# A change to a kernel

A Trainium2 kernel in raw Bass for eight cores. Each change is traced through the code before it is run; then its result is given, and at the end why.

## The inputs

From the reference program:

~~~python
D_MODEL = 1024
BATCH = 1
SEQ = 512
DEPTH = 1
RWKV_HEAD_DIM = 64
RWKV_WIDTH = D_MODEL // 2
RWKV_HEADS = RWKV_WIDTH // RWKV_HEAD_DIM
RWKV_DECAY_LORA = 64
RWKV_AAA_LORA = 64
RWKV_GATE_LORA = 128
RWKV_LN_EPS = 64e-5
HGRN_HEAD_DIM = 128
HGRN_WIDTH = D_MODEL // 2
HGRN_HEADS = HGRN_WIDTH // HGRN_HEAD_DIM
HGRN_VALUE_DIM = HGRN_WIDTH // HGRN_HEADS
HGRN_CHUNK = 64
F_FLOOR = 1e-30
MLA_HEADS = 8
MLA_Q_RANK = D_MODEL // 4
MLA_KV_RANK = D_MODEL // 8
MLA_NOPE_DIM = 64
MLA_ROPE_DIM = 32
MLA_V_DIM = 64
MLA_WIDTH = MLA_HEADS * MLA_V_DIM
MLA_SCALE = (MLA_NOPE_DIM + MLA_ROPE_DIM) ** -0.5
Q_BLOCK = 128
ROPE_THETA = 10000.0
NEG_BIG = -1e30
N_BRANCHES = 3
D_FF = 2816
CONV_WIDTH = 3
NORM_EPS = 1e-6
RW_SIZES = (RWKV_WIDTH, RWKV_WIDTH, RWKV_WIDTH, RWKV_DECAY_LORA, RWKV_AAA_LORA, RWKV_GATE_LORA)
HG_SIZES = (HGRN_WIDTH, HGRN_WIDTH, HGRN_WIDTH, HGRN_WIDTH)
MLA_SIZES = (MLA_Q_RANK, MLA_KV_RANK, MLA_ROPE_DIM)
RW_COLS = sum(RW_SIZES)
~~~

The reference program's inputs, by name, type and shape, before any split over the cores:

~~~text
x: float32 [1, 512, 1024]
c: float32 [1, 1024]
positions: int32 [1, 512]
ada_w: float32 [1, 1024, 6144]
ada_b: float32 [1, 6144]
w_in: float32 [1, 1024, 7328]
rwkv_mu: float32 [1, 1792]
rwkv_w0: float32 [1, 512]
rwkv_w2: float32 [1, 64, 512]
rwkv_a0: float32 [1, 512]
rwkv_a2: float32 [1, 64, 512]
rwkv_g2: float32 [1, 128, 512]
rwkv_k_k: float32 [1, 512]
rwkv_k_a: float32 [1, 512]
rwkv_r_k: float32 [1, 8, 64]
rwkv_ln_w: float32 [1, 512]
rwkv_ln_b: float32 [1, 512]
hgrn_lb: float32 [1, 512]
hgrn_norm_w: float32 [1, 128]
mla_q_norm_w: float32 [1, 256]
mla_w_uq: float32 [1, 256, 768]
mla_kv_norm_w: float32 [1, 128]
mla_w_ukv: float32 [1, 128, 1024]
branch_proj_a: float32 [1, 512, 1024]
branch_proj_b: float32 [1, 512, 1024]
branch_proj_c: float32 [1, 512, 1024]
w_out: float32 [1, 1024, 1024]
ffn_w_up: float32 [1, 1024, 5632]
ffn_conv_w: float32 [1, 3, 5632]
ffn_conv_b: float32 [1, 5632]
ffn_w_down: float32 [1, 2816, 1024]
final_norm_w: float32 [1024]
~~~

## The kernel

This version passes the check below. Parts that the changes do not touch are left out, as marked.

~~~python
from contextlib import ExitStack
import numpy as np
import concourse.bass as bass
from concourse import mybir
F32 = mybir.dt.float32
F32R = mybir.dt.float32r
I32 = mybir.dt.int32
ALU = mybir.AluOpType
ACT = mybir.ActivationFunctionType
AX = mybir.AxisListType
CORES = 8
P = 128
T = 512
D = 1024
KD = D // P
FF = 2816
NF = FF // P
W = P
W0 = T - W
OWN = T // CORES
# ... lines 21 to 26 stand in the diff
CHUNKS = T // CH
HG = 4
ML = 8
NOPE, ROPE = 64, 32
QK = NOPE + ROPE
MLA_SCALE = QK ** -0.5
NORM_EPS, RWKV_EPS = 1e-6, 64e-5
RW_COL, HG_COL, ML_COL, GATE_COL = 0, 1792, 3840, 4256
# ... lines 35 to 40 left out
def make_constants():
# ... lines 42 to 47 left out
    for n in (2, 4, 8, 16, 32):
        first = [x for x in range(CH) if (x // n) % 2 == 0]
        levels.append(np.array([[float((tt % CH // (2 * n) == x // (2 * n)) and (tt // n) % 2 == 1) for x in first]
                                for tt in range(P)], np.float32))
    c["level"] = np.concatenate(levels, 1)
# ... lines 53 to 61 stand in the diff
    hg = []
    for n in (1, 2, 4, 8, 16, 32, 64):
        second = [x for x in range(P) if (x // n) % 2 == 1]
        hg.append(np.array([[int((ss // (2 * n) == x // (2 * n)) and (ss // n) % 2 == 0) for x in second]
                            for ss in range(P)], np.int32))
    c = {k: c[k] for k in ("ident", "ones", *c)}
# ... lines 68 to 73 left out
def plan(a):
    groups, tiles = [], []
    kt = lambda w: w.rearrange("(k p) n -> p k n", p=P)
    ada, win, wo = kt(a["ada_w"][0]), kt(a["w_in"][0]), kt(a["w_out"][0])
    up, down = kt(a["ffn_w_up"][0]), kt(a["ffn_w_down"][0])
    proj = [kt(a[f"branch_proj_{b}"][0]) for b in "abc"]
# ... lines 80 to 91 left out
    for c0, names in ((1536, (12, 13)), (512, (4, 5)), (768, (6, 7)), (0, (0, 1)), (256, (2, 3)), (1024, (8, 9)),
                      (1280, (10, 11))):
        g = group("in", [(win[:, :, c0:c0 + 256], 0, 256)], KD, 256)
        tiles += [("rw_window" if x == 13 or x < 4 else "rw", x, g, (P * m, P * m + P)) for m, x in enumerate(names)]
    def gate(i):
        tiles.append(("gate", i, halves_of_k(win, GATE_COL + 512 * i, 512), (0, 512)))
# ... lines 98 to 100 left out
        tiles.append(("ada", g, g, (0, 256)))
# ... lines 102 to 105 left out
            tiles.append(("mod", g, g, (0, 256)))
# ... lines 107 to 124 left out
    tiles.append(("cq", 0, g, (0, P)))
    one_mod()
    tiles.append(("cq", 1, g, (P, 2 * P)))
    c0 = ML_COL + 256
    g = group("in", [(win[:, :, c0:c0 + 160], 0, 160), (win[:, :, c0 + 144:c0 + 160], 160, 16),
                        (win[:, :, c0 + 128:c0 + 144], 176, 16)], KD, 192)
    tiles.extend([("ckv", 0, g, (0, P)), ("kr", 0, g, (P, 192))])
# ... lines 132 to 134 left out
        for half in range(2):
            g = group("raw", [(proj[b][:, :, 512 * half:512 * (half + 1)], 0, 512)], 4, 512)
            tiles.append(("proj", 2 * b + half, g, (0, 512)))
    for half in range(2):
# ... lines 139 to 143 left out
        tiles.append(("up", t, g - 1, (0, 512)))
# ... lines 145 to 147 left out
def trunk(nc, a, out):
    groups, tiles = plan(a)
    ctx = ExitStack()
    with ctx:
        def sb(name, shape, dt=F32, c=ctx):
            return c.enter_context(nc.sbuf_tensor(name, shape, dt))
        sems = {}
        def sem(name):
            if name not in sems:
                sems[name] = ctx.enter_context(nc.semaphore(name))
            return sems[name]
# ... lines 159 to 166 left out
        late = sb("late", [P, 24, T])
        const = sb("const", [P, CONST_F.shape[1]])
        consti = sb("consti", [P, 7, CH], I32)
        vec = sb("vec", [P, V_ROWS])
        convv = sb("convv", [P, 2, 88])
        mod = sb("mod", [P, 48])
        condw = sb("condw", [P, KD, 32])
        small = sb("small", [P, 96])
# ... lines 175 to 182 stand in the diff
        ps = [banks[:, b, :] for b in range(8)]
        def cst(name):
            lo, hi = CONST_AT[name]
            return const[:, lo:hi]
        ident = cst("ident")
        ones = cst("ones")
        heads = cst("heads")
        def col(row, n=1):
            return vec[:, row:row + n]
        def flat(v):
# ... lines 193 to 199 stand in the diff
        LAST = small[:, 32:40]
        HALO_VALID = small[:, 64:65]
        xtok = flat(arena[:, 0:8, :]).rearrange("p (a d) -> p a d", a=4)
# ... lines 203 to 211 left out
        K, V, DEC, AA, KK = (arena[:, 4 * i:4 * i + 4, :] for i in range(5))
        R, YV = four(20), four(21)
# ... lines 214 to 217 left out
        LORA, LW = arena[:, 28, :], arena[:, 29, :]
        TM = arena[:, 28, :].rearrange("p (h q t) -> p h q t", h=2, q=PAIRS)
# ... lines 220 to 228 left out
        QT, GL = ar_space[:, 1280:1408], ar_space[:, 1408:1536]
# ... lines 230 to 234 left out
        HZ, HV, HQ, HOG = K, AA, four(16), four(22)
# ... lines 236 to 241 left out
        HVT = arena[:, 30:34, :].rearrange("p h (c t) -> p h c t", c=4)
        HKT = flat(arena[:, 34:37, :]).rearrange("p (h c t) -> p h c t", h=HG, c=3)
# ... lines 244 to 246 left out
        SUF = flat(arena[:, 41:44, :]).rearrange("p (h t) -> p h t", h=HG)
# ... lines 248 to 255 left out
        SIN, COS, ANG, RED = (PAD[:, i, :] for i in range(4))
        KHD, VM = late[:, 0:8, :], late[:, 8:12, :]
# ... lines 258 to 272 stand in the diff
        units = [i for i, t in enumerate(tiles) if t[0] in ("rw", "f", "i", "ckv", "kr")]
        unit_of = {i: u for u, i in enumerate(units)}
        ada_no = {g: n for n, g in enumerate([g for g, x in enumerate(groups) if x[0] == "ada"])}
        G_TAIL = next(t[2] for t in tiles if t[0] == "out")
        G_UP = next(t[2] for t in tiles if t[0] == "up")
# ... lines 278 to 286 left out
        for i, (kind, arg, g, cols) in enumerate(tiles):
# ... lines 288 to 312 left out
        for i, (kind, arg, g, cols) in enumerate(tiles):
            last_tile[g] = i if kind != "mod" else last_tile[g]
# ... lines 315 to 323 left out
        def by_k(g):
            nk, n = groups[g][2], groups[g][3]
            return slot[g][:, 0:nk * n].rearrange("p (k n) -> p k n", k=nk)
        def split_part(buf, u, i):
            m0, m1 = tiles[i][3]
            return buf[:, u % 2, 0:KD * (m1 - m0)].rearrange("p (k n) -> p k n", k=KD)
# ... lines 330 to 342 stand in the diff
        unit_pair = {units[u]: units[u - 1] for u in range(1, len(units)) if tiles[units[u]][2] == tiles[units[u - 1]][2]}
        first_step = {}
        for n, (i, k, _) in enumerate(FILL):
            first_step.setdefault(i, first_step.get(unit_pair.get(i), n))
# ... lines 347 to 351 left out
        def _(sp):
            rows = [("ada_b", V_ADA, 48), ("rwkv_mu", V_MU, 14), ("rwkv_w0", V_W0, 4), ("rwkv_a0", V_A0, 4),
# ... lines 354 to 356 left out
            def load(g):
                kind, parts, nk, n = groups[g]
                if reuse.get(g):
                    sp.wait_ge(sem(reuse[g][0]), reuse[g][1])
                for src, off, w in parts:
                    sp.dma_start(by_k(g)[:, :, off:off + w], src).then_inc(sem(landed[g][0]), 16)
            early = MOD_ORDER
            for name, r0, n in rows:
                sp.dma_start(vrows[r0:r0 + n, :], a[name].rearrange("(r p) -> r p", p=P)).then_inc(sem("ld_vec"), 16)
            cw = a["ffn_conv_w"].rearrange("(r p) -> r p", p=P)
            sp.dma_start(crow[0:88, 0, :], cw[0:88, :]).then_inc(sem("ld_vec"), 16)
            sp.dma_start(crow[0:44, 1, :], cw[88:132, :]).then_inc(sem("ld_vec"), 16)
            sp.dma_start(crow[44:88, 1, :], a["ffn_conv_b"].rearrange("(r p) -> r p", p=P)).then_inc(sem("ld_vec"), 16)
            sp.dma_start(VROW, a["valid"].rearrange("(o t) -> o t", o=1)).then_inc(sem("ld_valid"), 16)
# ... lines 371 to 376 left out
            for g in early[2:] + list(range(len(MOD_ORDER), len(groups))):
                load(g)
                if g == g_of("rw", 4):
                    sp.wait_ge(sem("mod_row"), 1)
                    sp.dma_start(LW[0:64, :], a["rwkv_w2"][0]).then_inc(sem("ld_lora"), 16)
                    sp.dma_start(LW[64:128, :], a["rwkv_a2"][0]).then_inc(sem("ld_lora"), 16)
                    sp.dma_start(const[:, 2 * P:], a["const_f"][:, 2 * P:]).then_inc(sem("ld_const"), 16)
                if g == g_of("rw_window", 2):
# ... lines 385 to 392 stand in the diff
                if g == g_of("gate", 0) + 1:
                    sp.wait_ge(sem("hg_tail"), HG)
                    for k in range(2):
                        sp.dma_start(by_head(WUQ[:, k, :], NOPE), uq[:, k, :, 0:NOPE]).then_inc(sem("ld_mla"), 16)
                    sp.dma_start(by_head(WUK, NOPE), ukv[:, :, 0:NOPE]).then_inc(sem("ld_mla"), 16)
                    sp.dma_start(by_head(WUV, NOPE), ukv[:, :, NOPE:P]).then_inc(sem("ld_mla"), 16)
                    for k in range(2):
# ... lines 400 to 413 stand in the diff
                for i in (i for i in units if tiles[i][2] == g):
                    u = unit_of[i]
# ... lines 416 to 435 left out
        def _(pe):
            def tile_bank(i):
# ... lines 438 to 443 stand in the diff
                    strip = slice(32 * (k % 4), 32 * (k % 4) + 32)
                    q = pe.matmul(o[strip, 0:256], condw[:, k, :], by_k(g)[:, k, :], start=k < 4, stop=k >= 4)
                return q
            def products(i, k0, k1, o):
                kind, arg, g, (m0, m1) = tiles[i]
                depth = DEPTH.get(kind, KD)
                if i in unit_of:
                    u = unit_of[i]
                    hi, lo = split_part(whi, u, i), split_part(wlo, u, i)
                    if k0 == 0:
                        pe.wait_ge(sem(lowered(u)[0]), lowered(u)[1])
                    o = o[0:m1 - m0, :]
                    for k in range(k0, k1):
                        if i == 0:
                            pe.wait_ge(sem("h_split"), k + 1)
                        pe.matmul(o, hi[:, k, :], hhi[:, k, :], start=k == 0, stop=False)
                        pe.matmul(o, hi[:, k, :], hlo[:, k, :], start=False, stop=False)
                        q = pe.matmul(o, lo[:, k, :], hhi[:, k, :], start=False, stop=k == depth - 1)
                elif kind in ("rw_window", "q", "o", "cq"):
                    t0 = 0 if kind == "rw_window" else HALO
                    if k0 == 0:
                        pe.wait_ge(sem(landed[g][0]), landed[g][1])
                        pe.wait_ge(sem("h_window"), 1)
                    for k in range(k0, k1):
                        q = pe.matmul(o[:, 0:HALO + W - t0], by_k(g)[:, k, m0:m1], hwin[:, k, t0:], start=k == 0, stop=k == depth - 1)
                elif kind == "ada":
                    q = row_sums(g, o)
                elif kind == "mod":
                    pe.wait_ge(*freed(tile_at["ada", g]))
                    row = sums[:, ada_no[g] % 2, :]
                    if 12 <= ada_no[g] < 20:
# ... lines 475 to 491 stand in the diff
                    q.then_inc(sem("tile_ready"), 1)
            taken, point_no, bank = [0], [0], [None]
            def point():
                n = done_steps[point_no[0]]
                point_no[0] += 1
                for i, k0, k1 in FILL[taken[0]:n]:
                    if k0 == 0:
                        bank[0] = tile_bank(i)
                        if tiles[i][0] == "proj":
                            pe.wait_ge(sem(("rw_out", "hg_out", "oc_copied")[tiles[i][1] // 2]), (1, 1, ML)[tiles[i][1] // 2])
# ... lines 502 to 507 left out
            pe.transpose(ps[6][:, 256:344], crow[0:88, 1, :], ident[0:88, 0:88]).then_inc(sem("vec_in_psum"), 1)
            pe.wait_ge(sem("ld_valid"), 16)
            pe.matmul(ps[7], ones[0:1, :], VROW, start=True, stop=True).then_inc(sem("vec_in_psum"), 1)
# ... lines 511 to 569 left out
            for j in range(RW_TILES):
# ... lines 571 to 615 left out
                for l, n in enumerate((2, 4, 8, 16, 32)):
                    for p in range(PAIRS):
                        for h in range(2):
                            for c in range(2):
                                first = TM[half_of(c), h, p, :].rearrange("p (b w n) -> p b w n", w=2, n=n)[:, :, 0, :]
# ... lines 621 to 664 left out
                for p in range(PAIRS):
                    for part in range(3):
                        for h in range(2):
                            for c in range(2):
                                rows, hs, b = half_of(c), half_of(h), ps[4 + c]
# ... lines 670 to 705 left out
            def hgrn_turn(n):
# ... lines 707 to 715 left out
                src, chunks = (HV, 4) if n < HG else (SUF, 3)
# ... lines 717 to 798 left out
            pe.wait_ge(sem("rope_keys"), ML - 1)
# ... lines 800 to 817 left out
            for h in range(ML):
                turn_probs(h)
                if h + 2 < ML:
                    score(h + 2)
                point()
                if h:
# ... lines 824 to 857 stand in the diff
            for t in range(NF // 2):
                g = G_DOWN + t
                pe.wait_ge(sem(landed[g][0]), landed[g][1])
# ... lines 861 to 869 stand in the diff
            def link(ins):
                steps[0] += 1
                ins.then_inc(sem("act_chain"), 1)
                act.wait_ge(sem("act_chain"), steps[0])
            staged = [0]
            N_UNITS_RW = sum(i < N_RW for i in units) + 2
            def stage(upto):
                while staged[0] <= min(upto, len(units) - 1):
# ... lines 878 to 884 left out
                    act.activation(split_part(whi, u, i), by_k(g)[:, :, m0:m1], ACT.Copy).then_inc(sem("w_hi"), 1)
# ... lines 886 to 892 left out
            def read_out(i):
                kind, arg = tiles[i][0], tiles[i][1]
# ... lines 895 to 898 left out
                if kind == "ada":
                    act.activation(sums[:, ada_no[arg] % 2, :], b[:, 0:256], ACT.Copy).then_inc(sem(f"bank_free{i % 2}"), 1)
                    return
                if kind == "f" or kind == "i":
                    act.wait_ge(sem("rw_hats"), arg + 1)
                    q = act.activation((HZ if kind == "f" else HV)[:, arg, :], b, ACT.Copy)
                elif kind == "q" or kind == "o":
# ... lines 906 to 912 stand in the diff
                elif kind == "ckv":
                    act.wait_ge(sem("bonus_ready"), 1)
                    q = act.activation(CKV, b, ACT.Copy)
                else:
                    act.activation(KR[0:32, :], b[0:32, :], ACT.Copy)
# ... lines 918 to 939 left out
            act.activation(LAST, col(V_C, 8), ACT.Sigmoid).then_inc(sem("small_read"), 1)
            act.wait_ge(sem("small_set"), 1)
            act.activation(X_ROOT, X_SQ, ACT.Sqrt, bias=EPS, scale=1.0 / D).then_inc(sem("small_read"), 1)
            act.wait_ge(sem("vec_in_psum"), 2)
            act.activation(VALID, ps[7], ACT.Copy).then_inc(sem("small_read"), 1)
# ... lines 945 to 990 left out
            for j in range(RW_TILES):
# ... lines 992 to 995 left out
                def turned(l):
# ... lines 997 to 1040 left out
            def hgrn_token_major(n):
                act.wait_ge(sem("hg_tok_turned"), n + 1)
                h, src = n % HG, ps[3 + 2 * (n % 2)]
                dst, src = (HVT[:, h, :, :], src) if n < HG else (HKT[:, h, :, :], src[:, 0:3 * P])
# ... lines 1045 to 1055 left out
                    act.wait_ge(*freed(tile_at["cq", 0]))
                    act.wait_ge(*freed(tile_at["cq", 1]))
# ... lines 1058 to 1066 left out
                    act.wait_ge(*freed(tile_at["ckv", 0]))
# ... lines 1068 to 1084 left out
            act.activation(HSCR.rearrange("p a t -> p (a t)"), ps[5], ACT.Sqrt, bias=EPS, scale=1.0 / P).then_inc(sem("hg_rooted"), 1)
# ... lines 1086 to 1090 left out
            for t in range(4):
                act.wait_ge(sem("vm_done"), t + 1)
                act.activation(VM[:, t, :], ps[7 - t % 2], ACT.Copy).then_inc(sem("vm_copied"), 1)
            act.wait_ge(sem("rope_key"), 1)
            for h in range(POOL_KEYS, ML):
                act.activation(KHD[NOPE:QK, h, :], KHD[NOPE:QK, 0, :], ACT.Copy).then_inc(sem("rope_keys"), 1)
            point()
            point()
            def prob(h):
# ... lines 1100 to 1102 left out
                act.activation(PRB[:, h % 2, :], ps[2 + h % 2], ACT.Exp, bias=small[:, 48 + h % 2:49 + h % 2],
                               scale=MLA_SCALE, accum_out=small[:, 50 + h % 2:51 + h % 2]).then_inc(sem("prob"), 1)
# ... lines 1105 to 1107 left out
            for h in range(ML):
# ... lines 1109 to 1111 left out
                act.activation(PT[:, h % 2, :], ps[4 + h % 2], ACT.Copy).then_inc(sem("pt_copied"), 1)
                point()
# ... lines 1114 to 1136 stand in the diff
                    act.wait_ge(sem("glu_ready"), t - 1)
                act.activation(SIG[t % 2], TAP[3 * (t % 2)][:, 2:4, :], ACT.Sigmoid).then_inc(sem("gate_sig"), 1)
            for t in range(UP_TILES):
                i = tile_at["up", t]
# ... lines 1141 to 1147 stand in the diff
            gate_sigmoid(UP_TILES - 1)
# ... lines 1149 to 1160 stand in the diff
            def link(ins):
                steps[0] += 1
                ins.then_inc(sem("dve_chain"), 1)
                dve.wait_ge(sem("dve_chain"), steps[0])
            mul, add, sub = ALU.mult, ALU.add, ALU.subtract
            read_to, point_no = [N_RW], [0]
            def read_out(i):
                kind, arg, g, _ = tiles[i]
                b = ps[i % 2]
                if kind == "mod":
                    n = ada_no[g]
                    dve.wait_ge(sem("tile_ready"), i + 1)
# ... lines 1173 to 1189 stand in the diff
                        if branch == 1:
                            link(q)
                        else:
                            q.then_inc(sem("rows_in"), 1)
# ... lines 1194 to 1199 left out
            dve.memset(small[:, 1:2], RWKV_EPS).then_inc(sem("small_set"), 1)
# ... lines 1201 to 1268 left out
            def key_norm(j, k):
# ... lines 1270 to 1273 left out
                elif k < 5:
                    part = nrm[:, P * (k - 1):P * k]
# ... lines 1276 to 1297 left out
            for i in range(N_RW):
                kind, x = tiles[i][0], tiles[i][1]
                bk = ps[i % 2]
                dst = LORA if x == 12 else GL if x == 13 else R[:, x, :] if x < 4 else (K, V)[x // 4 - 1][:, x % 4, :]
# ... lines 1302 to 1329 left out
            last = LAST.unsqueeze(2).broadcast_to([P, CHUNKS, CH])
# ... lines 1331 to 1337 left out
            def rotary_angles(k):
                magic, c1, c2 = 12582912.0, 6.28125, 0.0019350051879882812
# ... lines 1340 to 1345 left out
                else:
                    dst, quarter = ((SIN, 0.0), (COS, 0.25))[(k - 2) // 8]
# ... lines 1348 to 1366 left out
            for j in range(RW_TILES):
# ... lines 1368 to 1386 left out
                for l, n in enumerate((2, 4, 8, 16, 32)):
# ... lines 1388 to 1401 left out
                    first = TM.rearrange("p h (g e) (b w n) -> p e (h g) b w n", e=2, w=2, n=n)[:, :, :, :, 0, :]
# ... lines 1403 to 1526 left out
            dve.wait_ge(*freed(tile_at["kr", 0]))
# ... lines 1528 to 1544 left out
            for i in range(4):
                rows = slice(32 * i, 32 * i + 32)
# ... lines 1547 to 1563 left out
            def copy_head(h):
                dve.wait_ge(sem("oc_done"), h + 1)
                rows = slice(64 * (h % 2), 64 * (h % 2) + 64)
                dve.tensor_copy(outs[rows, 8 + h // 2, :], ps[6 + h % 2][rows, 0:W]).then_inc(sem("oc_copied"), 1)
# ... lines 1568 to 1570 left out
            for h in range(ML):
# ... lines 1572 to 1576 left out
                if h + 2 < ML:
                    row_max(h + 2)
                point()
                if h:
# ... lines 1581 to 1608 stand in the diff
                u = ps[2 + t % 2][:, 0:4 * ROWS].rearrange("p (s f t) -> p s f t", s=2, f=2)
                taps = [TAP[3 * (t % 2) + i] for i in range(3)]
                wide = [v.rearrange("p (s f) t -> p s f t", s=2) for v in taps]
                dve.wait_ge(sem("u_turned"), t + 1)
# ... lines 1613 to 1622 left out
                link(dve.tensor_tensor(SIG[2], taps[0][:, 0:2, :], taps[0][:, 2:4, :], mul))
                dve.wait_ge(sem("gate_sig"), t + 1)
# ... lines 1625 to 1641 stand in the diff
        "mla_kv_norm_w", "mla_w_ukv", "branch_proj_a", "branch_proj_b", "branch_proj_c", "w_out", "ffn_w_up",
        "ffn_conv_w", "ffn_conv_b", "ffn_w_down", "final_norm_w"]
_FLAT = {"c", "ada_b", "rwkv_mu", "rwkv_w0", "rwkv_a0", "rwkv_k_k", "rwkv_k_a", "rwkv_r_k", "rwkv_ln_w", "rwkv_ln_b",
         "hgrn_lb", "hgrn_norm_w", "mla_q_norm_w", "mla_kv_norm_w", "ffn_conv_w", "ffn_conv_b", "final_norm_w"}
def core_masks(core):
    first = T - OWN * (core + 1)
# ... lines 1648 to 1651 left out
def kernel(**inputs):
# ... lines 1653 to 1661 left out
    for core in range(CORES):
        n = OWN * (core + 1)
        own = dict(shared)
# ... lines 1665 to 1674 left out
~~~

## The check

Each version is built for the chip and then run in the instruction-level simulator with its race detector on. The run must end, and the outputs must be finite and agree with the reference within bounds. A version can fail by a data race, a semaphore race, a deadlock, NaN or inf, wrong values, a read of memory that it has not written, or a refusal by the build. The simulator fills memory that was never written with NaN and refuses most reads of bytes that still belong to an earlier tile. The race detector takes semaphore waits and drains, with what follows from them, as order. Queue order serves between TensorE's matmuls and transposes, except in the row-tile case below; on another engine it does not order a compute instruction's write after an earlier compute instruction's read, whatever the distance. It also counts as data races, when nothing orders them, two engines on one PSUM bank and 32-partition quadrant, reads included; two matmuls from different row tiles of one tiling mode into one bank and quadrant; and two Pool instructions in which different Q7 cores both read or both write the same 16 partitions, the cores being counted from each operand's start partition. A wait on an engine's compute instruction covers its earlier compute instructions. Most reads of SBUF or PSUM bytes last written under another tensor's name are refused, padding included.

## Change 1, to the kernel above

~~~diff
--- before.py
+++ after.py
@@ -21,6 +21,10 @@
 HALO = 2
 ROWS = OWN + HALO
 R0 = T - ROWS
+STRIP = 32
+OWN_COLS, HALO_COLS = 256, 128
+COLS = OWN_COLS + HALO_COLS
+KEPT = OWN + STRIP
 RW_TILES = 4
 CH = 64
 PAIRS = T // P
@@ -53,9 +57,8 @@
     c["ones"] = np.ones((P, P), np.float32)
     c["heads"] = ((s // CH) == (t // CH)).astype(np.float32)
     c["eye64"] = (s % CH == np.arange(CH)[None, :]).astype(np.float32)
-    j = np.arange(ROWS)[None, :]
-    c["halo_last"] = (s == (j + HALO) % ROWS).astype(np.float32)
-    c["halo_first"] = (s == (j - HALO) % ROWS).astype(np.float32)
+    c["fold_own"] = (s % OWN == t % OWN).astype(np.float32)
+    c["fold_halo"] = (s % STRIP == t % STRIP).astype(np.float32)
     inv = (10000.0 ** (-np.arange(0, ROPE, 2, dtype=np.float32) / ROPE)).astype(np.float32)
     c["freq"] = np.tile(inv, P // 16)[:, None].astype(np.float32)
     c["rsign"] = np.where(np.arange(P) % ROPE < ROPE // 2, -1.0, 1.0)[:, None].astype(np.float32)
@@ -175,8 +178,8 @@
         hwin = sb("hwin", [P, KD, HALO + W])
         outs = sb("outs", [P, 12, W])
         GATES = sb("gates", [P, 6, T])
-        G1 = sb("gate1", [P, D])
-        G2 = sb("gate2", [P, D])
+        G1 = sb("gate1", [P, 2, COLS])
+        G2 = sb("gate2", [P, 2, COLS])
         PAD = sb("padded", [P, 4, T])
         arena = sb("arena", [P, 47, T])
         banks = ctx.enter_context(nc.psum_tensor("bank", [P, 8, T], F32))
@@ -193,7 +196,6 @@
             return v.rearrange("p a t -> p (a t)")
         def four(u):
             return arena[:, u, :].rearrange("p (a t) -> p a t", a=4)
-        hrows = hwin[:, :, HALO + R0 - W0:]
         EPS, REPS = small[:, 0:1], small[:, 1:2]
         LBV, OMLB = small[:, 4:8], small[:, 8:12]
         ONE_MU = small[:, 16:30]
@@ -258,15 +260,17 @@
         QH = flat(late[:, 12:14, :]).rearrange("p (h t) -> p h t", h=ML)
         PRB, PT = late[:, 14:16, :], late[:, 16:18, :]
         SMASK = late[:, 18, :]
-        Y = flat(GATES[:, 0:2, :])
-        X2, X1, XN = (flat(late[:, 2 * i:2 * i + 2, :]) for i in range(3))
-        YT, H2T = (flat(late[:, 2 * i:2 * i + 2, :])[:, 0:KD * ROWS].rearrange("p (k t) -> p k t", k=KD) for i in (3, 4))
-        U = late[:, 10:12, :]
+        Y = GATES[:, 0:2, 0:COLS]
+        X2, X1, XN = (late[:, 2 * i:2 * i + 2, 0:COLS] for i in range(3))
+        YT, H2T = (flat(late[:, 2 * i:2 * i + 2, :])[:, 0:KD * KEPT].rearrange("p (k t) -> p k t", k=KD) for i in (3, 4))
+        U = late[:, 10:12, 0:COLS]
         TAP = [late[:, 12 + i // 2, 256 * (i % 2):256 * (i % 2) + 256].rearrange("p (c t) -> p c t", c=4) for i in range(6)]
         SIG = [late[:, 15, 128 * i:128 * i + 128].rearrange("p (c t) -> p c t", c=2) for i in range(4)]
         GLU = flat(late[:, 16:19, :])[:, 0:NF * OWN].rearrange("p (f t) -> p f t", f=NF)
-        FIN, XR = flat(late[:, 19:21, :]), flat(late[:, 21:23, :])
+        FIN, XR = late[:, 19:21, 0:OWN_COLS], late[:, 21:23, 0:COLS]
         SQ = late[:, 23, :]
+        SQ1, ROOT1, RSTD1 = small[:, 66:70], small[:, 70:72], small[:, 72:74]
+        SQ2, ROOT2, RSTD2 = small[:, 44:46], small[:, 46:47], small[:, 47:48]
         POOL_KEYS = 5
         MOD_ORDER = [0, 4, 1, 5, 2, 6, 3, 7]
         SHIFT_ORDER = [2 * g + m for g in MOD_ORDER if g < 4 for m in range(2)]
@@ -330,13 +334,13 @@
         def freed(i):
             return sem(f"bank_free{i % 2}"), i // 2 + 1
         tile_at = {(t[0], t[1]): i for i, t in enumerate(tiles)}
-        STEP = {"f": 1, "i": 1, "ckv": 1, "kr": 1, "gate": 1, "proj": 1, "q": 4, "o": 4, "cq": 4, "ada": 8, "mod": 1}
+        STEP = {"f": 1, "i": 1, "ckv": 1, "kr": 1, "gate": 2, "proj": 1, "q": 4, "o": 4, "cq": 4, "ada": 8, "mod": 1}
         DEPTH = {"proj": 4, "mod": 1}
         FILL = [(i, k, k + STEP[t[0]]) for i, t in enumerate(tiles) if t[0] in STEP
                 for k in range(0, DEPTH.get(t[0], KD), STEP[t[0]])]
         N_RW = 2 * 7
-        POINTS = ([3, 2] + [2, 2] * 5 + [2, 2, 2] + [1] * 5) * RW_TILES
-        POINTS += [14, 2, 4, 3, 3, 3, 3, 2, 2] + [0, 0, 4, 3] + [2] + [1] * (ML - 1) + [8]
+        POINTS = ([3, 2] + [2, 2] * 2 + [2, 1] * 3 + [2, 2, 1] + [1] * 5) * RW_TILES
+        POINTS += [14, 2, 4, 2, 2, 1, 1, 1, 1] + [0, 0, 4, 3] + [2] + [1] * (ML - 1) + [8]
         done_steps = np.cumsum(POINTS).tolist()
         assert sum(POINTS) >= len(FILL), (sum(POINTS), len(FILL))
         LEAD = 5
@@ -385,8 +389,15 @@
                     sp.dma_start(ANG.bitcast(I32), a["positions"].partition_broadcast(P)).then_inc(sem("ld_pos"), 16)
                     sp.dma_start(consti[:].rearrange("p a b -> p (a b)"), a["const_i"]).then_inc(sem("ld_masks"), 16)
                     b = a["ada_b"].rearrange("(j d) -> j d", d=D)
-                    sp.dma_start(G1[:], b[2].partition_broadcast(P)).then_inc(sem("ld_gate_bias"), 16)
-                    sp.dma_start(G2[:], b[5].partition_broadcast(P)).then_inc(sem("ld_gate_bias"), 16)
+                    for gate, v in ((G1, b[2]), (G2, b[5])):
+                        by_half = v.rearrange("(p h c) -> h p c", p=2, h=2)
+                        by_strip = v.rearrange("(p s c) -> s p c", p=2, s=4)
+                        for h in range(2):
+                            sp.dma_start(gate[OWN * h:OWN * (h + 1), :, 0:OWN_COLS], by_half[h].partition_broadcast(OWN)
+                                         ).then_inc(sem("ld_gate_bias"), 16)
+                        for x in range(4):
+                            sp.dma_start(gate[STRIP * x:STRIP * (x + 1), :, OWN_COLS:COLS], by_strip[x].partition_broadcast(STRIP)
+                                         ).then_inc(sem("ld_gate_bias"), 16)
                 if g == g_of("cq", 0):
                     sp.wait_ge(sem("rw_hats"), RW_TILES)
                     sp.dma_start(GW, a["rwkv_g2"][0]).then_inc(sem("ld_lora"), 16)
@@ -400,14 +411,20 @@
                         sp.dma_start(by_head(WROPE[:, k, :], ROPE), uq[:, k, :, NOPE:QK]).then_inc(sem("ld_mla"), 16)
                     sp.wait_ge(sem("tile_ready"), tile_at["kr", 0] + 1)
                     sp.dma_start(SMASK, a["score_mask"]).then_inc(sem("ld_smask"), 16)
-                    sp.dma_start(XR[0:OWN, :], a["x"][T - OWN:T, :]).then_inc(sem("ld_rows"), 16)
-                    sp.dma_start(XR[OWN:ROWS, :], a["x"][R0:T - OWN, :]).then_inc(sem("ld_rows"), 16)
-                    sp.dma_start(FIN[0:OWN, :], a["final_norm_w"].partition_broadcast(OWN)).then_inc(sem("ld_rows"), 16)
+                    own = a["x"][T - OWN:T, :].rearrange("t (p h c) -> h t p c", p=2, h=2)
+                    halo = a["x"][R0:R0 + STRIP, :].rearrange("t (p s c) -> s t p c", p=2, s=4)
+                    fin = a["final_norm_w"].rearrange("(p h c) -> h p c", p=2, h=2)
+                    for h in range(2):
+                        sp.dma_start(XR[OWN * h:OWN * (h + 1), :, 0:OWN_COLS], own[h]).then_inc(sem("ld_rows"), 16)
+                        sp.dma_start(FIN[OWN * h:OWN * (h + 1), :, :], fin[h].partition_broadcast(OWN)).then_inc(sem("ld_rows"), 16)
+                    for x in range(4):
+                        sp.dma_start(XR[STRIP * x:STRIP * (x + 1), :, OWN_COLS:COLS], halo[x]).then_inc(sem("ld_rows"), 16)
+            result = out.rearrange("t (p h c) -> p h t c", p=2, h=2)
             for half in range(2):
                 sp.wait_ge(sem("result"), half + 1)
-                sp.dma_start(out[:, 512 * half:512 * half + 512], XN[0:OWN, 512 * half:512 * half + 512]
-                             ).then_inc(sem("stored"), 16)
-            sp.wait_ge(sem("stored"), 32)
+                for h in range(2):
+                    sp.dma_start(result[half, h], XN[OWN * h:OWN * (h + 1), half, 0:OWN_COLS]).then_inc(sem("stored"), 16)
+            sp.wait_ge(sem("stored"), 64)
         @block.gpsimd
         def _(pool):
             for g in range(G_UP):
@@ -438,6 +455,13 @@
                 if i >= 2:
                     pe.wait_ge(*freed(i - 2))
                 return ps[i % 2]
+            def own_rows(o, lhs, w, first, last):
+                for h in range(2):
+                    for m in range(2):
+                        r0 = OWN * h + STRIP * m
+                        q = pe.matmul(o[r0:r0 + STRIP, :], lhs[:, STRIP * m:STRIP * (m + 1)],
+                                      w[:, OWN_COLS * h:OWN_COLS * (h + 1)], start=first, stop=last)
+                return q
             def row_sums(g, o):
                 pe.wait_ge(sem(landed[g][0]), landed[g][1])
                 for k in range(KD):
@@ -475,17 +499,30 @@
                         for m in range(2):
                             q = pe.matmul(o[:, m:m + 1], row[:, P * m:P * (m + 1)], ones[:, 0:1], start=True, stop=True)
                     else:
-                        q = pe.matmul(o[:, 0:256], ones, row, start=True, stop=True)
+                        half = ada_no[g] % 2
+                        pe.matmul(o[OWN * half:OWN * (half + 1), 0:OWN_COLS], ones[:, 0:OWN], row, start=True, stop=True)
+                        for m in range(2):
+                            x = 2 * half + m
+                            q = pe.matmul(o[STRIP * x:STRIP * (x + 1), OWN_COLS:COLS], ones[:, 0:STRIP],
+                                          row[:, P * m:P * (m + 1)], start=True, stop=True)
                 else:
-                    rows = {"gate": hrows, "out": YT, "up": H2T}.get(kind)
                     for k in range(k0, k1):
                         if k % 4 == 0:
                             pe.wait_ge(sem(landed[g + k // 4][0]), landed[g + k // 4][1])
                         if kind == "proj":
-                            lhs = outs[:, 4 * (arg // 2) + k, R0 - W0:W]
+                            v = outs[:, 4 * (arg // 2) + k, :]
+                            own, halo = v[:, W - OWN:W], v[:, R0 - W0:R0 - W0 + STRIP]
+                        elif kind == "gate":
+                            v = hwin[:, k, :]
+                            own, halo = v[:, HALO + W - OWN:HALO + W], v[:, HALO + R0 - W0:HALO + R0 - W0 + STRIP]
                         else:
-                            lhs = rows[:, k, :]
-                        q = pe.matmul(o[0:ROWS, :], lhs, by_k(g + k // 4)[:, k % 4, :], start=k == 0, stop=k == depth - 1)
+                            v = (YT if kind == "out" else H2T)[:, k, :]
+                            own, halo = v[:, 0:OWN], v[:, OWN:KEPT]
+                        w = by_k(g + k // 4)[:, k % 4, :]
+                        own_rows(o[:, 0:OWN_COLS], own, w, k == 0, False)
+                        for x in range(4):
+                            q = pe.matmul(o[STRIP * x:STRIP * (x + 1), OWN_COLS:COLS], halo, w[:, P * x:P * (x + 1)],
+                                          start=False, stop=k == depth - 1)
                         if k == 3 and depth == KD:
                             q.then_inc(sem("first_half"), 1)
                 if kind == "ada" or k1 == depth:
@@ -824,34 +861,47 @@
                     head_out(h - 1)
             head_out(ML - 1)
             point()
-            def turn_rows(src, how, bank0):
-                for d in range(KD):
-                    if d % 4 == 0:
-                        pe.wait_ge(sem("rows_in"), turned[0] // 4 + 1)
-                    q = pe.matmul(ps[bank0 + d // 4][:, ROWS * (d % 4):ROWS * (d % 4 + 1)], src[0:ROWS, P * d:P * (d + 1)],
-                                  how[0:ROWS, :], start=True, stop=True)
-                    turned[0] += 1
-                    if d % 4 == 3:
-                        q.then_inc(sem("rows_turned"), 1)
-            turned = [0]
-            turn_rows(Y, cst("halo_last"), 2)
-            pe.wait_ge(sem("rows_out"), 2)
+            def turn_block(dst, src, width):
+                own = dst.rearrange("p (h c t) -> p c h t", h=2, c=2)
+                for c in range(2):
+                    pe.matmul(own[:, c, :, width - OWN:width] if width == ROWS else own[:, c, :, 0:OWN], src[:, P * c:P * (c + 1)],
+                              ident.rearrange("p (h t) -> p h t", h=2), start=True, stop=True)
+                n = width - OWN
+                by_strip = dst.rearrange("p (s t) -> p s t", s=4)
+                halo = by_strip[:, :, 0:n] if width == ROWS else by_strip[:, :, OWN:width]
+                return pe.matmul(halo, src[:, OWN_COLS:COLS], ident.rearrange("p (s t) -> p s t", s=4)[:, :, 0:n],
+                                 start=True, stop=True)
+            for p in range(2):
+                pe.wait_ge(sem("rows_in"), p + 1)
+                turn_block(ps[2 + p][:, 0:4 * KEPT], Y[:, p, :], KEPT).then_inc(sem("rows_turned"), 1)
             for half in range(2):
                 i = tile_at["out", half]
-                products(i, 0, KD, tile_bank(i))
-            turn_rows(XN, cst("halo_first"), 4)
+                o = tile_bank(i)
+                for k in (0, 4):
+                    if half == 0:
+                        pe.wait_ge(sem("rows_out"), k // 4 + 1)
+                    products(i, k, k + 4, o)
+            for half in range(2):
+                pe.wait_ge(sem("row_squares"), 2 * half + 2)
+                for m, name in enumerate(("fold_own", "fold_halo")):
+                    q = pe.matmul(ps[6][:, m:m + 1], cst(name), SQ1[:, 2 * half + m:2 * half + m + 1],
+                                  start=half + m == 0, stop=half + m == 2)
+            q.then_inc(sem("row_summed"), 1)
+            for p in range(2):
+                pe.wait_ge(sem("rows_in"), 3 + p)
+                turn_block(ps[4 + p][:, 0:4 * KEPT], XN[:, p, :], KEPT).then_inc(sem("rows_turned"), 1)
             def turn_up(t):
                 pe.wait_ge(sem("u_copied"), t + 1)
                 if t >= 2:
                     pe.wait_ge(sem("conv_read"), t - 1)
-                for c in range(4):
-                    q = pe.transpose(ps[2 + t % 2][:, ROWS * c:ROWS * (c + 1)], U[0:ROWS, t % 2, P * c:P * (c + 1)],
-                                     ident[0:ROWS, 0:ROWS])
-                q.then_inc(sem("u_turned"), 1)
-            pe.wait_ge(sem("h2_ready"), KD + 1)
+                turn_block(ps[2 + t % 2][:, 0:4 * ROWS], U[:, t % 2, :], ROWS).then_inc(sem("u_turned"), 1)
             for t in range(UP_TILES):
                 i = tile_at["up", t]
-                products(i, 0, KD, tile_bank(i))
+                o = tile_bank(i)
+                for k in (0, 4):
+                    if t == 0:
+                        pe.wait_ge(sem("h2_ready"), k // 4 + 1)
+                    products(i, k, k + 4, o)
                 if t:
                     turn_up(t - 1)
             turn_up(UP_TILES - 1)
@@ -861,9 +911,13 @@
                 pe.wait_ge(sem("glu_ready"), t + 1)
                 for k in range(2):
                     for half in range(2):
-                        q = pe.matmul(ps[6 + half][0:OWN, :], GLU[:, 2 * t + k, :], by_k(g)[:, k, 512 * half:512 * half + 512],
-                                      start=t + k == 0, stop=t == NF // 2 - 1 and k == 1)
+                        q = own_rows(ps[6][:, OWN_COLS * half:OWN_COLS * (half + 1)], GLU[:, 2 * t + k, :],
+                                     by_k(g)[:, k, 512 * half:512 * half + 512], t + k + half == 0, t == NF // 2 - 1 and k + half == 2)
                 q.then_inc(sem("down_part"), 1)
+            for half in range(2):
+                pe.wait_ge(sem("row_squares"), 5 + half)
+                q = pe.matmul(ps[2][:, 0:1], cst("fold_own"), SQ2[:, half:half + 1], start=half == 0, stop=half == 1)
+            q.then_inc(sem("row_summed"), 1)
         @block.scalar
         def _(act):
             steps = [0]
@@ -906,7 +960,7 @@
                     act.wait_ge(sem("rw_hats"), arg + 1)
                     q = act.activation((HQ if kind == "q" else HOG)[:, arg, :], b[:, 0:W], ACT.Copy)
                 elif kind == "gate":
-                    q = act.activation(GATES[0:ROWS, arg, :], b[0:ROWS, :], ACT.Sigmoid)
+                    q = act.activation(GATES[:, arg, 0:COLS], b[:, 0:COLS], ACT.Sigmoid)
                     act.wait_ge(sem("rw_hats"), RW_TILES if arg < 4 else 1)
                 elif kind == "cq":
                     q = act.activation(CQ[:, arg, :], b[:, 0:W], ACT.Copy)
@@ -1114,23 +1168,26 @@
                 if h + 2 < ML:
                     prob(h + 2)
             point()
-            for n in range(2):
-                act.wait_ge(sem("rows_turned"), n + 1)
-                act.activation(YT[:, 4 * n:4 * n + 4, :], ps[2 + n][:, 0:4 * ROWS].rearrange("p (k t) -> p k t", k=4), ACT.Copy
+            for p in range(2):
+                act.wait_ge(sem("rows_turned"), p + 1)
+                act.activation(YT[:, 4 * p:4 * p + 4, :], ps[2 + p][:, 0:4 * KEPT].rearrange("p (k t) -> p k t", k=4), ACT.Copy
                                ).then_inc(sem("rows_out"), 1)
             act.activation(small[:, 92:93], EPS, ACT.Sqrt)
             for half in range(2):
                 act.wait_ge(sem("x_half"), half + 1)
-                act.activation(SQ[0:ROWS, :], X1[0:ROWS, 512 * half:512 * half + 512], ACT.Square,
-                               accum_out=small[0:ROWS, 66 + half:67 + half]).then_inc(sem("row_squares"), 1)
-                act.wait_ge(sem("row_squares"), half + 1)
+                if half:
+                    act.wait_ge(sem("row_squares"), 2)
+                for m, (c0, c1) in enumerate(((0, OWN_COLS), (OWN_COLS, COLS))):
+                    act.activation(SQ[:, c0:c1], X1[:, half, c0:c1], ACT.Square, accum_out=SQ1[:, 2 * half + m:2 * half + m + 1]
+                                   ).then_inc(sem("row_squares"), 1)
             act.wait_ge(sem("row_summed"), 1)
-            act.activation(small[0:ROWS, 69:70], small[0:ROWS, 68:69], ACT.Sqrt, bias=EPS[0:ROWS, :], scale=1.0 / D
-                           ).then_inc(sem("row_rooted"), 1)
-            for d in range(0, KD // 2):
-                act.wait_ge(sem("rows_turned"), 3 + d // 4)
-                act.activation(H2T[:, d, :], ps[4 + d // 4][:, ROWS * (d % 4):ROWS * (d % 4 + 1)], ACT.Identity,
-                               scale=mod[:, 32 + d:33 + d], bias=mod[:, 24 + d:25 + d]).then_inc(sem("h2_value"), 1)
+            act.activation(ROOT1, ps[6][:, 0:2], ACT.Sqrt, bias=EPS, scale=1.0 / D).then_inc(sem("row_rooted"), 1)
+            for p in range(2):
+                act.wait_ge(sem("rows_turned"), 3 + p)
+                for k in (0, 1):
+                    d = 4 * p + k
+                    act.activation(H2T[:, d, :], ps[4 + p][:, KEPT * k:KEPT * (k + 1)], ACT.Identity,
+                                   scale=mod[:, 32 + d:33 + d], bias=mod[:, 24 + d:25 + d]).then_inc(sem("h2_value"), 1)
             def gate_sigmoid(t):
                 act.wait_ge(sem("conv_done"), t + 1)
                 if t >= 2:
@@ -1141,7 +1198,7 @@
                 act.wait_ge(sem("tile_ready"), i + 1)
                 if t >= 2:
                     act.wait_ge(sem("u_turned"), t - 1)
-                act.activation(U[0:ROWS, t % 2, :], ps[i % 2][0:ROWS, :], ACT.Copy).then_inc(sem("u_copied"), 1)
+                act.activation(U[:, t % 2, :], ps[i % 2][:, 0:COLS], ACT.Copy).then_inc(sem("u_copied"), 1)
                 act.sem_inc(sem(f"bank_free{i % 2}"), 1)
                 if t:
                     gate_sigmoid(t - 1)
@@ -1149,12 +1206,10 @@
             act.activation(small[:, 93:94], EPS, ACT.Sqrt)
             for half in range(2):
                 act.wait_ge(sem("x_half"), half + 3)
-                act.activation(SQ[0:OWN, :], X2[0:OWN, 512 * half:512 * half + 512], ACT.Square,
-                               accum_out=small[0:OWN, 72 + half:73 + half]).then_inc(sem("row_squares"), 1)
-                act.wait_ge(sem("row_squares"), half + 3)
+                act.activation(SQ[:, OWN_COLS * half:OWN_COLS * (half + 1)], X2[:, half, 0:OWN_COLS], ACT.Square,
+                               accum_out=SQ2[:, half:half + 1]).then_inc(sem("row_squares"), 1)
             act.wait_ge(sem("row_summed"), 2)
-            act.activation(small[0:OWN, 75:76], small[0:OWN, 74:75], ACT.Sqrt, bias=EPS[0:OWN, :], scale=1.0 / D
-                           ).then_inc(sem("row_rooted"), 1)
+            act.activation(ROOT2, ps[2][:, 0:1], ACT.Sqrt, bias=EPS, scale=1.0 / D).then_inc(sem("row_rooted"), 1)
         @block.vector
         def _(dve):
             steps = [0]
@@ -1173,17 +1228,18 @@
                     if 12 <= n < 20:
                         q = dve.tensor_tensor(mod[:, 2 * n:2 * n + 2], b[:, 0:2], vec[:, 2 * n:2 * n + 2], add)
                     else:
-                        dve.wait_ge(sem("ld_gate_bias"), 32)
-                        dst = (G1 if n < 12 else G2)[:, 256 * (n % 4):256 * (n % 4) + 256]
-                        q = dve.tensor_tensor(dst, b[:, 0:256], dst, add)
+                        dve.wait_ge(sem("ld_gate_bias"), 192)
+                        part = slice(OWN * (n % 2), OWN * (n % 2) + OWN)
+                        dst = (G1 if n < 12 else G2)[part, n % 4 // 2, :]
+                        q = dve.tensor_tensor(dst, b[part, 0:COLS], dst, add)
                     q.then_inc(sem(f"bank_free{i % 2}"), 1)
                 elif kind == "proj":
                     branch, half = arg // 2, arg % 2
-                    gate, y = GATES[0:ROWS, arg, :], GATES[0:ROWS, half, :]
+                    gate, y = GATES[:, arg, 0:COLS], GATES[:, half, 0:COLS]
                     dve.wait_ge(sem("tile_ready"), i + 1)
                     dve.wait_ge(*freed(tile_at["gate", 0]))
                     dve.wait_ge(*freed(tile_at["gate", 1]))
-                    link(dve.tensor_tensor(gate, gate, b[0:ROWS, :], mul))
+                    link(dve.tensor_tensor(gate, gate, b[:, 0:COLS], mul))
                     dve.sem_inc(sem(f"bank_free{i % 2}"), 1)
                     if branch:
                         q = dve.tensor_tensor(y, y, gate, add)
@@ -1581,28 +1637,31 @@
                     copy_head(h - 1)
             copy_head(ML - 1)
             point()
-            dve.wait_ge(sem("ld_rows"), 48)
+            dve.wait_ge(sem("ld_rows"), 128)
             for half in range(2):
                 i = tile_at["out", half]
-                n = slice(512 * half, 512 * half + 512)
                 dve.wait_ge(sem("tile_ready"), i + 1)
-                link(dve.tensor_tensor(X1[0:ROWS, n], ps[i % 2][0:ROWS, :], G1[0:ROWS, n], mul))
+                link(dve.tensor_tensor(X1[:, half, :], ps[i % 2][:, 0:COLS], G1[:, half, :], mul))
                 dve.sem_inc(sem(f"bank_free{i % 2}"), 1)
-                dve.tensor_tensor(X1[0:ROWS, n], X1[0:ROWS, n], XR[0:ROWS, n], add).then_inc(sem("x_half"), 1)
+                dve.tensor_tensor(X1[:, half, :], X1[:, half, :], XR[:, half, :], add).then_inc(sem("x_half"), 1)
             link(dve.tensor_scalar(mod[:, 32:40], mod[:, 32:40], 1.0, None, add))
-            dve.wait_ge(sem("row_squares"), 2)
-            dve.tensor_tensor(small[0:ROWS, 68:69], small[0:ROWS, 66:67], small[0:ROWS, 67:68], add).then_inc(sem("row_summed"), 1)
+            dve.wait_ge(sem("x_half"), 2)
             dve.wait_ge(sem("row_rooted"), 1)
-            link(dve.reciprocal(small[0:ROWS, 70:71], small[0:ROWS, 69:70]))
+            link(dve.reciprocal(RSTD1, ROOT1))
             for half in range(2):
-                n = slice(512 * half, 512 * half + 512)
-                dve.tensor_scalar(XN[0:ROWS, n], X1[0:ROWS, n], small[0:ROWS, 70:71], None, mul).then_inc(sem("rows_in"), 1)
-            for d in range(KD // 2, KD):
-                dve.wait_ge(sem("rows_turned"), 3 + d // 4)
-                dve.tensor_scalar(H2T[:, d, :], ps[4 + d // 4][:, ROWS * (d % 4):ROWS * (d % 4 + 1)], mod[:, 32 + d:33 + d],
-                                  mod[:, 24 + d:25 + d], mul, add).then_inc(sem("h2_value"), 1)
-            dve.wait_ge(sem("h2_value"), KD)
-            dve.tensor_scalar(H2T[:, :, 0:HALO], H2T[:, :, 0:HALO], HALO_VALID, None, mul).then_inc(sem("h2_ready"), KD + 1)
+                dve.tensor_scalar(XN[:, half, 0:OWN_COLS], X1[:, half, 0:OWN_COLS], RSTD1[:, 0:1], None, mul)
+                dve.tensor_scalar(XN[:, half, OWN_COLS:COLS], X1[:, half, OWN_COLS:COLS], RSTD1[:, 1:2], None, mul
+                                  ).then_inc(sem("rows_in"), 1)
+            for p in range(2):
+                dve.wait_ge(sem("rows_turned"), 3 + p)
+                for k in (2, 3):
+                    d = 4 * p + k
+                    q = dve.tensor_scalar(H2T[:, d, :], ps[4 + p][:, KEPT * k:KEPT * (k + 1)], mod[:, 32 + d:33 + d],
+                                          mod[:, 24 + d:25 + d], mul, add)
+                link(q)
+                dve.wait_ge(sem("h2_value"), 2 * p + 2)
+                halo = H2T[:, 4 * p:4 * p + 4, OWN:OWN + HALO]
+                dve.tensor_scalar(halo, halo, HALO_VALID, None, mul).then_inc(sem("h2_ready"), 1)
             def conv_vector(v, t):
                 return v.rearrange("p (s f) -> p s f", s=2)[:, :, 2 * t:2 * t + 2].unsqueeze(3).broadcast_to([P, 2, 2, OWN])
             for t in range(UP_TILES):
@@ -1625,17 +1684,14 @@
                 dve.tensor_tensor(GLU[:, 2 * t:2 * t + 2, :], SIG[2], SIG[t % 2], mul).then_inc(sem("glu_ready"), 1)
             dve.wait_ge(sem("down_part"), NF // 2)
             for half in range(2):
-                n = slice(512 * half, 512 * half + 512)
-                link(dve.tensor_tensor(X2[0:OWN, n], ps[6 + half][0:OWN, :], G2[0:OWN, n], mul))
-                dve.tensor_tensor(X2[0:OWN, n], X2[0:OWN, n], X1[0:OWN, n], add).then_inc(sem("x_half"), 1)
-            dve.wait_ge(sem("row_squares"), 4)
-            dve.tensor_tensor(small[0:OWN, 74:75], small[0:OWN, 72:73], small[0:OWN, 73:74], add).then_inc(sem("row_summed"), 1)
+                x2 = X2[:, half, 0:OWN_COLS]
+                link(dve.tensor_tensor(x2, ps[6][:, OWN_COLS * half:OWN_COLS * (half + 1)], G2[:, half, 0:OWN_COLS], mul))
+                dve.tensor_tensor(x2, x2, X1[:, half, 0:OWN_COLS], add).then_inc(sem("x_half"), 1)
+            dve.wait_ge(sem("x_half"), 4)
             dve.wait_ge(sem("row_rooted"), 2)
-            link(dve.reciprocal(small[0:OWN, 76:77], small[0:OWN, 75:76]))
-            dve.wait_ge(sem("ld_rows"), 48)
+            link(dve.reciprocal(RSTD2, ROOT2))
             for half in range(2):
-                n = slice(512 * half, 512 * half + 512)
-                dve.scalar_tensor_tensor(XN[0:OWN, n], X2[0:OWN, n], small[0:OWN, 76:77], FIN[0:OWN, n], mul, mul
+                dve.scalar_tensor_tensor(XN[:, half, 0:OWN_COLS], X2[:, half, 0:OWN_COLS], RSTD2, FIN[:, half, :], mul, mul
                                          ).then_inc(sem("result"), 1)
 _INS = ["c", "ada_w", "ada_b", "w_in", "rwkv_mu", "rwkv_w0", "rwkv_w2", "rwkv_a0", "rwkv_a2", "rwkv_g2",
         "rwkv_k_k", "rwkv_k_a", "rwkv_r_k", "rwkv_ln_w", "rwkv_ln_b", "hgrn_lb", "hgrn_norm_w", "mla_q_norm_w", "mla_w_uq",
~~~

### Trace

1. Hunks in order.
 - Constants: STRIP=32, OWN_COLS=256, HALO_COLS=128, COLS=384, KEPT=96, with OWN=64, ROWS=66, R0=446, W0=384.
 - `fold_own` and `fold_halo` replace two halo permutations in `const`.
 - G1, G2 become [P,2,384]. Y, X1, X2, XN, U, FIN and XR become split layouts in `GATES`/`late`. YT and H2T hold 8*96 columns. SQ1 to RSTD2 name columns of `small`.
 - Gate STEP goes 1 to 2; POINTS shrinks.
 - DMAs: `ld_gate_bias` 192, `ld_rows` 128, `stored` 64.
 - PE: `own_rows`, strip products, split mod products, `turn_block`, fold matmuls into ps[6] and ps[2], down product into ps[6] only.
 - ACT: reads on all 128 partitions, squares, roots from PSUM, H2T blocks k=0,1 of each p.
 - DVE: mod and proj read-outs, X1, XN, H2T blocks k=2,3 of each p, halo mask, X2, result.

2. Semaphore totals. Gate bias: 2 gates * (2+4) DMAs = 12, times 16 = 192, matching `wait_ge(sem("ld_gate_bias"), 192)`. Rows: 2*2+4 = 8 DMAs, 128, as waited. Stored: 2*2 DMAs, 64. All agree.

3. DMA shapes. `own[h]` is [64,2,256] against `XR[OWN*h:OWN*(h+1), :, 0:OWN_COLS]`, the same. `halo[x]` is [32,2,128] for tokens 446 to 477, all within x, against [32,2,128]. The result is [64,256] on both sides. The `b[2]` views give feature 512p+256h+c and 512p+128s+c, the same split as XR.

4. Fill schedule. The length per RW tile was 2+10+3+5 = 20 and is now 2+4+6+3+5 = 20, so the point count is kept. The sum goes from 144+60 = 204 to 128+52 = 180. Six gates lose 4 steps each, 24, so the assertion keeps its margin. The last entries `[0, 0, 4, 3] + [2] + [1]*7 + [8]` total 24, the six proj tiles of depth 4. The tail entries that shrink go from 16 to 8, which is two gates. The exact positions of the first four gates rest on plan lines left out.

5. Strip products and written bits. Gate at k=0: `own_rows` runs r0 = 0, 32, 64, 96 with start=True on columns 0:256, each clearing the bank in its own quadrant. Then four halo matmuls at 256:384 with start=False find clear bits and overwrite. At k=3 and k=7 everything accumulates. Could the strips conflict as row tiles? K is 128 throughout, so they are column tiles, which the Trainium skill's PSUM page lets share a bank. Operand ranges: hwin own 66:130, halo 64:96; outs own 64:128, halo 62:94. These are tokens 448.. and 446.., inside the written widths.

6. Mod product. For half=1, own goes to partitions 64:128 columns 0:256, halo x=2,3 to partitions 64:96 and 96:128. The second start clears bits, not data, and nothing accumulates later. DVE reads `b[part, 0:COLS]` on those same 64 partitions, all written. Features are 512p+256*half+128m, as in the bias.

7. `turn_block` at width 96. For c=1 the output columns are 96*(2h+1)+0:64 and the value is src[64h+t, 128+d], feature block 4p+2h+1. The halo writes 96s+64:96s+96 from src[32s+t, 256+d], block 4p+s. All 384 columns get filled. An identity product over 128 partitions reads every row, and Y, XN and U are written on all 128 partitions and 384 columns. At width 66 the halo uses 66s+0:2 and own 66k+2:66, so the conv order stays.

8. Row statistics. ACT raises `row_squares` to 2 and then 4; PE waits 2 and 4. In ps[6] column 0 starts, column 1 overwrites on clear bits, and half=1 adds. `fold_own` joins partitions 64 apart, `fold_halo` those 32 apart. Later ACT adds 5 and 6, and PE waits 5 and 6. ROOT1 is read from PSUM by ACT after `row_summed`. SQ reuse is held by `wait_ge(sem("row_squares"), 2)` and then by `row_summed`. These order.

9. H2T production. Bank use changed here. PE fills `ps[4 + p]` through `turn_block(...).then_inc(sem("rows_turned"), 1)`. ACT: `act.wait_ge(sem("rows_turned"), 3 + p)`, then for k in (0,1) reads `ps[4 + p][:, KEPT * k:KEPT * (k + 1)]`. DVE: `dve.wait_ge(sem("rows_turned"), 3 + p)`, then for k in (2,3) reads `ps[4 + p]` likewise.
 At p=0 ACT reads bank 4 columns 0:192 and DVE bank 4 columns 192:384, both on partitions 0:128. Does anything order the two?
 - DVE's only wait on ACT is `dve.wait_ge(sem("h2_value"), 2 * p + 2)`, which stands after its own reads of that p.
 - ACT waits on nothing from DVE between rows_turned 3 and its reads; the `rows_in` increments behind PE's turn come before DVE's PSUM reads.
 So bank 4 is read by two engines in all four quadrants with no edge between them. At p=1 bank 5 repeats this: DVE comes there after h2_value 2, which orders ACT's p=0 reads only.
 In the old code ACT took d 0 to 3 from ps[4] and DVE d 4 to 7 from ps[5], so the banks were apart. The PSUM page counts ScalarE-read with VectorE-read on one bank and quadrant as a collision, even on disjoint columns.

10. H2T data order apart from the bank. `link(q)` covers DVE's two blocks, h2_value 2 then 4 covers ACT's, and the mask at columns 64:66 precedes `h2_ready`. PE waits 1 and 2 before k 0:4 and 4:8. No SBUF race here.

11. Down and the end. In ps[6] half=0 starts and half=1 overwrites on clear bits, both accumulating later. The last fold in ps[2] follows row_squares 5, which descends from DVE's finished conv reads. X2 and XN address [P, half, 0:256]. No fault seen.

12. Weighing. Counts, layouts and accumulation flags hold. The unseen gate positions are a small risk. The collision of step 9 has both engines released by the same increment and no later edge, so the race detector should report it on any schedule. The forecast is a data race on bank 4 between ACT's and DVE's H2T reads.

Verdict before the run: it fails with a data race (chance of passing: 4 in 100).

### Result

The version failed with a data race.

~~~text
PsumBankConflict: PSUM bank conflict (core 0): Activation READ(bank) and the earlier DVE READ(bank) both use PSUM bank 4, partitions 0-31, and nothing orders them: the earlier instruction is DVE instruction #532 and engine Activation is only synchronized with DVE instructions through #528.
Prior Instruction I-6797 : DVE TensorScalarPtr out=[dt.float32@late_set+4384:[[12288, 128], [1, 96]]] in=[dt.float32@bank_set+2336:[[4096, 128], [1, 96]], dt.float32@mod_set+35:[[48, 128], [1, 1]], dt.float32@mod_set+27:[[48, 128], [1, 1]]] op0=AluOpType.mult reverse0=False op1=AluOpType.add reverse1=False apply_transpose=False is_tensor_scalar_addr=False is_scalar_tensor_tensor=False is_tensor_tensor_scan=False negate_second_output=False  update:S[dve_chain]++1
Current Instruction I-5666 : ACT Activation wait:S[rows_turned]>=3 out=[dt.float32@late_set+4096:[[12288, 128], [1, 96]]] in=[dt.float32@bank_set+2048:[[4096, 128], [1, 96]], dt.float32@mod_set+24:[[48, 128], [1, 1]], dt.float32@mod_set+32:[[48, 128], [1, 1]], 0] func=ActivationFunctionType.Identity  update:S[h2_value]++1
~~~

## Trying a fix

Step 9 of the trace found this fault. The Activation read is ACT's d=0 block of `ps[4]`, at bank_set+2048; the earlier DVE read, #532, is the k=3 block at +2336. Both need only `rows_turned` 3, and Activation is synchronized through #528. One reader per bank is needed.

~~~diff
--- before.py
+++ after.py
@@ -1183,10 +1183,8 @@
             act.wait_ge(sem("row_summed"), 1)
             act.activation(ROOT1, ps[6][:, 0:2], ACT.Sqrt, bias=EPS, scale=1.0 / D).then_inc(sem("row_rooted"), 1)
-            for p in range(2):
-                act.wait_ge(sem("rows_turned"), 3 + p)
-                for k in (0, 1):
-                    d = 4 * p + k
-                    act.activation(H2T[:, d, :], ps[4 + p][:, KEPT * k:KEPT * (k + 1)], ACT.Identity,
-                                   scale=mod[:, 32 + d:33 + d], bias=mod[:, 24 + d:25 + d]).then_inc(sem("h2_value"), 1)
+            act.wait_ge(sem("rows_turned"), 3)
+            for d in range(4):
+                act.activation(H2T[:, d, :], ps[4][:, KEPT * d:KEPT * (d + 1)], ACT.Identity,
+                               scale=mod[:, 32 + d:33 + d], bias=mod[:, 24 + d:25 + d]).then_inc(sem("h2_value"), 1)
             def gate_sigmoid(t):
                 act.wait_ge(sem("conv_done"), t + 1)
@@ -1654,11 +1652,13 @@
                                   ).then_inc(sem("rows_in"), 1)
             for p in range(2):
-                dve.wait_ge(sem("rows_turned"), 3 + p)
-                for k in (2, 3):
-                    d = 4 * p + k
-                    q = dve.tensor_scalar(H2T[:, d, :], ps[4 + p][:, KEPT * k:KEPT * (k + 1)], mod[:, 32 + d:33 + d],
-                                          mod[:, 24 + d:25 + d], mul, add)
-                link(q)
-                dve.wait_ge(sem("h2_value"), 2 * p + 2)
+                if p == 0:
+                    dve.wait_ge(sem("h2_value"), 4)
+                else:
+                    dve.wait_ge(sem("rows_turned"), 4)
+                    for k in range(4):
+                        d = 4 + k
+                        q = dve.tensor_scalar(H2T[:, d, :], ps[5][:, KEPT * k:KEPT * (k + 1)], mod[:, 32 + d:33 + d],
+                                              mod[:, 24 + d:25 + d], mul, add)
+                    link(q)
                 halo = H2T[:, 4 * p:4 * p + 4, OWN:OWN + HALO]
                 dve.tensor_scalar(halo, halo, HALO_VALID, None, mul).then_inc(sem("h2_ready"), 1)
~~~

ACT alone now reads bank 4 and DVE alone bank 5. ACT still raises `h2_value` four times, and DVE waits for all four before masking blocks 0 to 3; `link(q)` covers blocks 4 to 7 before their mask. `h2_ready` still ends at 2, so no wait is left short. The remaining risk is a second fault in the up, down or final part, which the stopped run had not yet checked. A pass is likely. Chance of passing: 85 in 100.

The patched version passed the check.

The pass confirms that the conflict is gone and that no later fault stood behind it; the patched version was not run on a chip. The patch cures the fault. It gives up more overlap than needed: DVE's bank 5 reads now also follow `dve.wait_ge(sem("h2_value"), 4)`. "One reader per bank is needed" is too strict: a wait between the two engines' reads of each bank would also serve.

## Why change 1 failed

The rule is on the Trainium skill's PSUM page: two engines on one bank and 32-partition quadrant collide, reads and disjoint columns included. Before the change the banks themselves protected these lines: ACT read d 0 to 3 from ps[4], DVE d 4 to 7 from ps[5]. A chip would be harmed where the reads overlap in time: error 1004 and mostly wrong data.

The trace in hindsight. The forecast was right. Step 9 decided it, and the message confirms it for partitions 0-31. The p=1 collision in bank 5 was not reported before the stop; the patched version removes it too, since only DVE reads ps[5] there.

Recounts agree: 12 gate-bias DMAs give 192, 8 row DMAs 128, 4 stores 64; POINTS sum 204 before and 180 after; the tail entries fall from 16 to 8. Step 4 rested in part on the left-out plan lines. The patched version keeps the layouts, the folds, the DMA counts and POINTS, and `h2_value` and `h2_ready` still end at 4 and 2, so its pass settles those doubts for the simulator.

To carry over. When a change packs PSUM data differently or re-splits its read-out between ScalarE and VectorE, list for each bank and 32-partition quadrant which engines touch it and find a wait between each pair, reads of disjoint columns included.
